# FFN gate/up stream: the low-half weight split of one chunk per trip moved from the Vector engine to an accumulating GpSimd DMA

A Trainium2 kernel in raw Bass, reviewed for correctness before it was run.

## The reference

~~~python
import jax, jax.numpy as jnp
from jax import lax
import numpy as np
D_MODEL = 2048
BATCH = 1
SEQ = 256
DEPTH = 1
HEAD_DIM = 128
D_MIX = D_MODEL
N_MIX_HEADS = D_MIX // HEAD_DIM
N_GMLP_GROUPS = N_MIX_HEADS // 4
N_RET_HEADS = (N_MIX_HEADS - N_GMLP_GROUPS) // 2
N_MLA_HEADS = N_MIX_HEADS - N_GMLP_GROUPS - N_RET_HEADS
RET_WIDTH = N_RET_HEADS * HEAD_DIM
MLA_WIDTH = N_MLA_HEADS * HEAD_DIM
GMLP_WIDTH = N_GMLP_GROUPS * HEAD_DIM
Q_LORA_RANK = D_MODEL // 4
KV_LORA_RANK = 512
QK_NOPE_DIM = 128
QK_ROPE_DIM = 64
V_HEAD_DIM = HEAD_DIM
QK_HEAD_DIM = QK_NOPE_DIM + QK_ROPE_DIM
CHUNK = 128
BLOCK_Q = 128
D_FF = ((8 * D_MODEL // 3 + 255) // 256) * 256
ROPE_BASE = 10000.0
EPS = 1e-6
IN_SIZES = [RET_WIDTH, RET_WIDTH, RET_WIDTH, RET_WIDTH,
            Q_LORA_RANK, KV_LORA_RANK, QK_ROPE_DIM,
            GMLP_WIDTH, GMLP_WIDTH]
IN_SPLITS = [int(s) for s in np.cumsum(IN_SIZES)[:-1]]
D_IN = int(sum(IN_SIZES))
kernel_name = "hybrid_retention_mla_gmlp_swiglu"
def rms_norm(x, gain):
    xf = x.astype(jnp.float32)
    y = xf * lax.rsqrt(jnp.mean(xf * xf, axis=-1, keepdims=True) + EPS)
    return (y * gain.astype(jnp.float32)).astype(x.dtype)
def rope_tables(positions, dim):
    inv = 1.0 / (ROPE_BASE ** (jnp.arange(0, dim, 2, dtype=jnp.float32) / dim))
    ang = positions.astype(jnp.float32)[..., None] * inv
    return jnp.cos(ang)[:, :, None, :], jnp.sin(ang)[:, :, None, :]
def apply_rope(x, cos, sin):
    x1, x2 = jnp.split(x.astype(jnp.float32), 2, axis=-1)
    return jnp.concatenate([x1 * cos - x2 * sin, x2 * cos + x1 * sin], axis=-1).astype(x.dtype)
def retention(q, k, v):
    B, S, H, Dh = q.shape
    n = S // CHUNK
    log_gamma = jnp.log1p(-jnp.exp2(-5.0 - jnp.arange(H, dtype=jnp.float32)))
    idx = jnp.arange(CHUNK, dtype=jnp.float32)
    rel = idx[:, None] - idx[None, :]
    inner_decay = jnp.where(rel >= 0, jnp.exp(log_gamma[:, None, None] * jnp.maximum(rel, 0.0)), 0.0)
    q_decay = jnp.exp(log_gamma[None, :] * (idx[:, None] + 1.0))
    k_decay = jnp.exp(log_gamma[None, :] * (CHUNK - 1.0 - idx[:, None]))
    chunk_decay = jnp.exp(log_gamma * CHUNK)
    qc = q.reshape(B, n, CHUNK, H, Dh)
    kc = k.reshape(B, n, CHUNK, H, Dh) * (Dh ** -0.5)
    vc = v.reshape(B, n, CHUNK, H, Dh)
    scores = jnp.einsum('bnihd,bnjhd->bnhij', qc, kc) * inner_decay.astype(q.dtype)
    inner = jnp.einsum('bnhij,bnjhd->bnihd', scores, vc)
    kv = jnp.einsum('bnjhd,bnjhe->bnhde', kc * k_decay[:, :, None].astype(k.dtype), vc).astype(jnp.float32)
    def step(state, kv_n):
        return chunk_decay[None, :, None, None] * state + kv_n, state
    _, prev = lax.scan(step, jnp.zeros((B, H, Dh, Dh), jnp.float32), jnp.moveaxis(kv, 1, 0))
    prev = jnp.moveaxis(prev, 0, 1).astype(q.dtype)
    cross = jnp.einsum('bnihd,bnhde->bnihe', qc * q_decay[:, :, None].astype(q.dtype), prev)
    return (inner + cross).reshape(B, S, H, Dh)
def causal_block_attention(q, k, v):
    B, S, H, Dqk = q.shape
    Dv = v.shape[-1]
    nb = S // BLOCK_Q
    scale = Dqk ** -0.5
    qb = jnp.moveaxis(q.reshape(B, nb, BLOCK_Q, H, Dqk), 1, 0)
    k_pos = jnp.arange(S)
    def one_block(args):
        i, q_blk = args
        s = jnp.einsum('bqhd,bkhd->bhqk', q_blk, k).astype(jnp.float32) * scale
        q_pos = i * BLOCK_Q + jnp.arange(BLOCK_Q)
        s = jnp.where(k_pos[None, :] <= q_pos[:, None], s, -jnp.inf)
        p = jax.nn.softmax(s, axis=-1).astype(v.dtype)
        return jnp.einsum('bhqk,bkhd->bqhd', p, v)
    out = lax.map(one_block, (jnp.arange(nb), qb))
    return jnp.moveaxis(out, 0, 1).reshape(B, S, H, Dv)
def chunked_spatial_gating(u, v, v_gain, w_s, b_s):
    B, S, G, Dg = v.shape
    n = S // CHUNK
    v = rms_norm(v, v_gain.reshape(G, Dg))
    mask = jnp.tril(jnp.ones((CHUNK, CHUNK), dtype=bool))
    w = jnp.where(mask[None], w_s, 0.0).astype(v.dtype)
    vc = v.reshape(B, n, CHUNK, G, Dg)
    s = jnp.einsum('gts,bnsgc->bntgc', w, vc) + b_s.T[None, None, :, :, None].astype(v.dtype)
    return u * s.reshape(B, S, G, Dg)
def hybrid_layer(x, rope_ret, rope_mla, attn_norm, w_in, mla_q_norm, w_uq, mla_kv_norm, w_ukv,
                 gmlp_v_norm, gmlp_w_s, gmlp_b_s, mix_norm, w_out, ffn_norm, w_gate, w_up, w_down):
    B, S, _ = x.shape
    h = rms_norm(x, attn_norm)
    z = h @ w_in
    r_q, r_k, r_v, r_g, c_q, c_kv, k_pe, g_u, g_v = jnp.split(z, IN_SPLITS, axis=-1)
    cos_r, sin_r = rope_ret
    rq = apply_rope(r_q.reshape(B, S, N_RET_HEADS, HEAD_DIM), cos_r, sin_r)
    rk = apply_rope(r_k.reshape(B, S, N_RET_HEADS, HEAD_DIM), cos_r, sin_r)
    y_ret = retention(rq, rk, r_v.reshape(B, S, N_RET_HEADS, HEAD_DIM))
    cos_m, sin_m = rope_mla
    mq = (rms_norm(c_q, mla_q_norm) @ w_uq).reshape(B, S, N_MLA_HEADS, QK_HEAD_DIM)
    q_nope, q_pe = jnp.split(mq, [QK_NOPE_DIM], axis=-1)
    mq = jnp.concatenate([q_nope, apply_rope(q_pe, cos_m, sin_m)], axis=-1)
    mkv = (rms_norm(c_kv, mla_kv_norm) @ w_ukv).reshape(B, S, N_MLA_HEADS, QK_NOPE_DIM + V_HEAD_DIM)
    k_nope, mv = jnp.split(mkv, [QK_NOPE_DIM], axis=-1)
    k_pe = apply_rope(k_pe.reshape(B, S, 1, QK_ROPE_DIM), cos_m, sin_m)
    mk = jnp.concatenate([k_nope, jnp.broadcast_to(k_pe, (B, S, N_MLA_HEADS, QK_ROPE_DIM))], axis=-1)
    y_mla = causal_block_attention(mq, mk, mv)
    gu = jax.nn.gelu(g_u).reshape(B, S, N_GMLP_GROUPS, HEAD_DIM)
    gv = jax.nn.gelu(g_v).reshape(B, S, N_GMLP_GROUPS, HEAD_DIM)
    y_gm = chunked_spatial_gating(gu, gv, gmlp_v_norm, gmlp_w_s, gmlp_b_s)
    y = jnp.concatenate([y_ret, y_mla, y_gm], axis=2)
    y = rms_norm(y, mix_norm.reshape(N_MIX_HEADS, HEAD_DIM)).reshape(B, S, D_MIX)
    y = jnp.concatenate([y[..., :RET_WIDTH] * jax.nn.silu(r_g), y[..., RET_WIDTH:]], axis=-1)
    x = x + y @ w_out
    h = rms_norm(x, ffn_norm)
    return x + (jax.nn.silu(h @ w_gate) * (h @ w_up)) @ w_down
def setup_inputs(seed: int = 0) -> dict:
    key = jax.random.key(seed)
    ks = jax.random.split(key, 20)
    f32 = jnp.float32
    def w(k, shape, fan_in):
        return jax.random.normal(k, shape, f32) * (fan_in ** -0.5)
    def gain(k, shape):
        return 1.0 + 0.02 * jax.random.normal(k, shape, f32)
    L = DEPTH
    tri = jnp.tril(jnp.ones((CHUNK, CHUNK), f32))
    w_s = jax.random.normal(ks[10], (L, N_GMLP_GROUPS, CHUNK, CHUNK), f32) * (CHUNK ** -0.5) * tri
    return {
        "x": jax.random.normal(ks[0], (BATCH, SEQ, D_MODEL), f32),
        "positions": jnp.broadcast_to(jnp.arange(SEQ, dtype=jnp.int32), (BATCH, SEQ)),
        "attn_norm": gain(ks[1], (L, D_MODEL)),
        "w_in": w(ks[2], (L, D_MODEL, D_IN), D_MODEL),
        "mla_q_norm": gain(ks[3], (L, Q_LORA_RANK)),
        "w_uq": w(ks[4], (L, Q_LORA_RANK, N_MLA_HEADS * QK_HEAD_DIM), Q_LORA_RANK),
        "mla_kv_norm": gain(ks[5], (L, KV_LORA_RANK)),
        "w_ukv": w(ks[6], (L, KV_LORA_RANK, N_MLA_HEADS * (QK_NOPE_DIM + V_HEAD_DIM)), KV_LORA_RANK),
        "gmlp_v_norm": gain(ks[7], (L, GMLP_WIDTH)),
        "gmlp_w_s": w_s,
        "gmlp_b_s": 1.0 + 0.02 * jax.random.normal(ks[11], (L, N_GMLP_GROUPS, CHUNK), f32),
        "mix_norm": gain(ks[12], (L, D_MIX)),
        "w_out": w(ks[13], (L, D_MIX, D_MODEL), D_MIX),
        "ffn_norm": gain(ks[14], (L, D_MODEL)),
        "w_gate": w(ks[15], (L, D_MODEL, D_FF), D_MODEL),
        "w_up": w(ks[16], (L, D_MODEL, D_FF), D_MODEL),
        "w_down": w(ks[17], (L, D_FF, D_MODEL), D_FF),
        "final_norm": gain(ks[18], (D_MODEL,)),
    }
def reference(x, positions, attn_norm, w_in, mla_q_norm, w_uq, mla_kv_norm, w_ukv, gmlp_v_norm,
              gmlp_w_s, gmlp_b_s, mix_norm, w_out, ffn_norm, w_gate, w_up, w_down, final_norm):
    rope_ret = rope_tables(positions, HEAD_DIM)
    rope_mla = rope_tables(positions, QK_ROPE_DIM)
    for l in range(DEPTH):
        x = hybrid_layer(x, rope_ret, rope_mla, attn_norm[l], w_in[l], mla_q_norm[l], w_uq[l],
                         mla_kv_norm[l], w_ukv[l], gmlp_v_norm[l], gmlp_w_s[l], gmlp_b_s[l],
                         mix_norm[l], w_out[l], ffn_norm[l], w_gate[l], w_up[l], w_down[l])
    return rms_norm(x, final_norm)
_drawn_inputs = setup_inputs
def setup_inputs(seed=0):
    import zlib
    import numpy as np
    out = dict(_drawn_inputs(seed))
    spreads = {}
    factors = {'mla_q_norm': 6.444,
     'mla_kv_norm': 4.258,
     'gmlp_v_norm': 8.0,
     'gmlp_b_s': 8.0,
     'mix_norm': 4.099,
     'ffn_norm': 4.75,
     'final_norm': 2.828}
    for name, (base, spread) in spreads.items():
        noise = np.random.default_rng([zlib.crc32(name.encode()), seed]).standard_normal(out[name].shape)
        drawn = base * np.exp(spread * noise) if base else spread * noise
        out[name] = __import__('jax').numpy.asarray(drawn.astype(out[name].dtype))
    for name, factor in factors.items():
        out[name] = (out[name] * factor).astype(out[name].dtype)
    return out
~~~

## The kernel before

This version passed the check below.

Parts that the change does not touch are left out, as marked.

~~~python
from contextlib import ExitStack
import numpy as np
import concourse.bass as bass
from concourse import mybir
F32 = mybir.dt.float32
F32R = mybir.dt.float32r
I32 = mybir.dt.int32
ACT = mybir.ActivationFunctionType
ALU = mybir.AluOpType
AX = mybir.AxisListType
P = 128
TOK = 2
D = 2048
KT = D // P
COLS = 512
KC = 4
RING = 4
AHEAD = 3
RH, MH, GH = 6, 6, 4
QK = 192
PE_W = 64
D_FF = 5632
FS = D_FF // COLS
HKT = D_FF // P
EPS = 1e-6
G_ATTN, G_Q, G_KV, G_MIX, G_FFN, G_BS, G_ROWS = 0, 16, 20, 24, 40, 56, 60
C0 = 24
UQ0 = 36
UKV0 = 39
G0 = 42
O0 = 50
FF0 = 66
FB = KT // 2
DN0 = FF0 + FS * FB
N_CHUNKS = DN0 + HKT
SUMS = (0, 2, 4)
NS = len(SUMS)
ACT_OUT = 768
C_BASE, GU_BASE, GV_BASE = 3072, 4160, 4672
C_W = [512, 288, 288]
OUT_ORDER = [(0, 0), (1, 0), (0, 1), (1, 1), (0, 2), (1, 2), (0, 3), (1, 3)] + [
    (s, g) for s in (2, 3) for g in range(4)]
READERS = {"rt": "a", "rs": "v", "ro": "a", "cq": "av", "ck": "av", "pt": "a",
           "ms": "v", "ptr": "a", "mo": "a", "gs": "v", "yt": "av", "xt2": "av", "xs2": "a"}
UNITS = {}
X_PIECES = [(0, 2), (2, 4), (4, 8), (8, 12), (12, 16)]
def put(step, *units):
    UNITS.setdefault(step, []).extend(units)
RT0 = 26
for _s in range(RT0, RT0 + RH + 2):
    for _kind, _lag in (("ro", 2), ("rs", 1), ("rt", 0)):
        if 0 <= _s - RT0 - _lag < RH:
            put(_s, (_kind, _s - RT0 - _lag))
put(32, ("cq", 0), ("cq", 1))
put(37, ("ck", 0), ("ck", 1))
put(38, ("yt", 0))
put(39, ("yt", 1), ("yt", 2))
put(40, ("pt", 0), ("pt", 1))
MS0 = 42
# ... lines 60 to 69 left out
XS_SPLIT = {59: 0, 60: 1, 63: 2}
MID = 51
ORDER = [u for s in sorted(UNITS) for u in UNITS[s]]
INDEX = {u: n for n, u in enumerate(ORDER)}
def read_by(engine, n):
    return sum(engine in READERS[u[0]] for u in ORDER[:n + 1])
def build(nc, t):
    with ExitStack() as ctx:
# ... lines 78 to 80 left out
        def sem(name):
            return ctx.enter_context(nc.semaphore(name))
        K = 1024
# ... lines 84 to 145 left out
        SG = Z4 + 9 * K + 512
# ... lines 147 to 155 left out
        SM = H0 + 64 * K
# ... lines 157 to 160 left out
        S = at("stats", SM + 1664, [192])
# ... lines 162 to 183 left out
        ps = ctx.enter_context(nc.psum_tensor("ps", [P, 8, 512], F32))
        bank = [ps[:, i, :] for i in range(8)]
        def unit_bank(u):
            return bank[4 + INDEX[u] % 4]
        raw_in = [sem(f"raw_in{i}") for i in range(4)]
        half_in = [sem("half_in0"), sem("half_in1")]
        half_hi, half_lo, warm_set = sem("half_hi"), sem("half_lo"), sem("warm_set")
        hi_ready, lo_ready = sem("hi_ready"), sem("lo_ready")
        chunk_used = sem("chunk_used")
        xT_in = [sem(f"xT_in{i}") for i in range(4)]
        x_in = [sem("x_in0"), sem("x_in1")]
        xT_hi_made, xT_made = sem("xT_hi_made"), sem("xT_made")
        gains_in, ident_in, consts_in, causal_in, pos_in = (
            sem(n) for n in ("gains_in", "ident_in", "consts_in", "causal_in", "pos_in"))
        ws_in, vgain_in, fnorm_in = sem("ws_in"), sem("vgain_in"), sem("fnorm_in")
        eps_set = sem("eps_set")
        unit_filled = sem("unit_filled")
        unit_act, unit_dve = sem("unit_act"), sem("unit_dve")
        acc_done, acc_free = sem("acc_done"), sem("acc_free")
        first_free = sem("first_free")
        xs_filled, xs_sum, xs_hi, xs_made = sem("xs_filled"), sem("xs_sum"), sem("xs_hi"), sem("xs_made")
        sum_step, tops_hi = sem("sum_step"), sem("tops_hi")
        mix_done, mix_first, mix_step = sem("mix_done"), sem("mix_first"), sem("mix_step")
        part_done, mixed = sem("part_done"), sem("mixed")
        ffn_done, gate_set, hid_made = sem("ffn_done"), sem("gate_set"), sem("hid_made")
        turned, hid_kept = sem("turned"), sem("hid_kept")
        dx_split, dx_made = sem("dx_split"), sem("dx_made")
        res_done, res_added = sem("res_done"), sem("res_added")
        down_done = sem("down_done")
        proj_done, proj_free = sem("proj_done"), sem("proj_free")
        angles, sines, trig = sem("angles"), sem("sines"), sem("trig")
        pool_step, dve_step = sem("pool_step"), sem("dve_step")
        rotated, silu_g, ret_ready = sem("rotated"), sem("silu_g"), sem("ret_ready")
        cq_scaled, ck_scaled = sem("cq_scaled"), sem("ck_scaled")
        kpe_put, pe_rotated = sem("kpe_put"), sem("pe_rotated")
        masked, exped, inverted = sem("masked"), sem("exped"), sem("inverted")
        ws_masked, gv_ready, gm_sum = sem("ws_masked"), sem("gv_ready"), sem("gm_sum")
        mla_ready, gm_ready = sem("mla_ready"), sem("gm_ready")
        gained, scaled_act, scaled_dve = sem("gained"), sem("scaled_act"), sem("scaled_dve")
        table_set, out_done = sem("table_set"), sem("out_done")
        ACC_C, ACC_G, ACC_O = 10, 16, 20
        DONE_C, DONE_G, DONE_O = 6, 9, 11
        x_v = t["x"].rearrange("b (t p) c -> p (b t) c", p=P)
        xT_v = t["xT"].rearrange("(k p) n -> p k n", p=P)
# ... lines 228 to 237 left out
        def _(sp):
            def load(n, slot, src):
                sp.wait_ge(chunk_used, n - (RING - 1))
                k, c = src.shape[1], src.shape[2]
                sp.dma_start(raw[slot][:, 0:k, 0:c], src).then_inc(raw_in[slot], 16)
            for n in range(4):
                sp.dma_start(xT_raw[:, 4 * n:4 * n + 4, :], xT_v[:, 4 * n:4 * n + 4, :]).then_inc(xT_in[n], 16)
                if n < 2:
                    sp.dma_start(raw[n][:, 0:2, :], w["w_in"][:, 4 * n:4 * n + 2, 0:COLS]).then_inc(half_in[n], 16)
                    sp.dma_start(raw[n][:, 2:4, :], w["w_in"][:, 4 * n + 2:4 * n + 4, 0:COLS]).then_inc(raw_in[n], 16)
                else:
                    sp.dma_start(raw[n][:], w["w_in"][:, 4 * n:4 * n + 4, 0:COLS]).then_inc(raw_in[n], 16)
            with sp.Fori(1, 6) as i:
                col = sp.snap(i * COLS)
# ... lines 252 to 265 left out
            for n in range(O0, FF0):
                s, g = OUT_ORDER[n - O0]
                load(n, n % 4, w["w_out"][:, 4 * g:4 * g + 4, s * COLS:(s + 1) * COLS])
            def load_rows(n, slot, src):
                sp.wait_ge(chunk_used, n - (RING - 1))
                sp.dma_start(raw[slot][:].rearrange("p a b -> p (a b)").unsqueeze(1), src).then_inc(raw_in[slot], 16)
            with sp.Fori(0, FS) as i:
                for p in range(FB):
# ... lines 274 to 281 left out
        @block.gpsimd
        def _(pool):
            step = 0
            def then(ins):
                nonlocal step
                step += 1
                ins.then_inc(pool_step, 1)
                pool.wait_ge(pool_step, step)
            pool.wait_ge(consts_in, 32)
            pool.wait_ge(pos_in, 16)
            then(nc.gpsimd.tensor_copy(pos_f, pos_i[:]))
            for b in range(TOK):
# ... lines 294 to 298 left out
                rest -= c
            parts.append(float(np.float32(rest)))
            for unit in (2.0 ** 20, 2.0 ** 10, 1.0):
                magic = 1.5 * 2.0 ** 23 * unit
                then(nc.gpsimd.tensor_scalar(turns[:], ang[:], 1.0 / (2.0 * np.pi), magic, ALU.mult, ALU.add))
                then(nc.gpsimd.tensor_scalar(turns[:], turns[:], -magic, None, ALU.add))
                for c in parts:
                    then(nc.gpsimd.tensor_scalar(ang_t[:], turns[:], c, None, ALU.mult))
                    then(nc.gpsimd.tensor_tensor(ang[:], ang[:], ang_t[:], ALU.subtract))
            lim = float(np.nextafter(np.float32(np.pi), np.float32(0)))
            then(nc.gpsimd.tensor_scalar(ang[:], ang[:], lim, -lim, ALU.min, ALU.max))
            pool.sem_inc(angles, 1)
            pool.wait_ge(sines, 5)
            then(nc.gpsimd.tensor_tensor(turns[:], ang_t[:], ang_t[:], ALU.mult))
            for dst, src in ((cos_r[:, :, 0:64], turns[:, :, 0:64]), (cos_r[:, :, 64:128], turns[:, :, 0:64]),
                             (cos_m[:, :, 0:32], turns[:, :, 64:96]), (cos_m[:, :, 32:64], turns[:, :, 64:96])):
                then(nc.gpsimd.tensor_scalar(dst, src, -2.0, 1.0, ALU.mult, ALU.add))
            pool.sem_inc(trig, 1)
            pool.wait_ge(ws_in, 16)
            nc.gpsimd.affine_select(out=wsT, in_=wsT, compare_op=ALU.is_ge, fill=0.0, base=0,
                                    pattern=[[0, GH], [1, P]], channel_multiplier=-1).then_inc(ws_masked, 1)
        @block.scalar
        def _(act):
            def high(n, k=KC, c=COLS):
                act.wait_ge(raw_in[n % 4], 16 * (n // 4 + 1))
                nc.scalar.activation(w_hi[n % 4][:, 0:k, 0:c], raw[n % 4][:, 0:k, 0:c], ACT.Copy).then_inc(hi_ready, 1)
            def high_at(i, body, n, k=KC):
                act.wait_ge(raw_in[n % 4], i * (4 * body) + 16 * (n // 4 + 1))
                nc.scalar.activation(w_hi[n % 4][:, 0:k, :], raw[n % 4][:, 0:k, :], ACT.Copy).then_inc(hi_ready, 1)
            def unit(u):
                act.wait_ge(unit_filled, INDEX[u] + 1)
                return unit_bank(u)
            def split_hi(u, dst, gain):
                b, kt = unit(u), 2 * u[1]
                for k in (kt, kt + 1):
                    ins = nc.scalar.activation(dst[:, k, :], b[:, (k - kt) * 256:(k - kt + 1) * 256], ACT.Copy,
                                               scale=gcols[:, gain + k:gain + k + 1])
                ins.then_inc(unit_act, 1)
            def root(norm, n, width):
                act.wait_ge(norm.summed, n)
                nc.scalar.activation(norm.rms, norm.ss, ACT.Sqrt, bias=eps, scale=1.0 / width).then_inc(norm.rooted, 1)
            def sum_squares(norm, n, out, in_, accum):
                if n:
# ... lines 342 to 344 left out
            act.wait_ge(eps_set, 1)
            nc.scalar.activation(nx.rms[:, 0:1], eps, ACT.Copy).then_inc(table_set, 1)
            def split_x_hi(piece):
                k0, k1 = X_PIECES[piece]
# ... lines 349 to 352 left out
                ins.then_inc(xT_hi_made, 1)
            def high_half(n, half, landed, made):
                act.wait_ge(landed, 16)
                nc.scalar.activation(w_hi[n][:, half:half + 2, :], raw[n][:, half:half + 2, :], ACT.Copy).then_inc(made, 1)
            act.wait_ge(gains_in, 16)
            split_x_hi(0)
# ... lines 359 to 363 left out
            high_half(1, 2, raw_in[1], hi_ready)
            def evacuate(n, count, dsts, func=ACT.Copy, scale=None, banks=0, out=acc_free):
                act.wait_ge(acc_done, count + 1)
                for b, dst in enumerate(dsts):
                    if b:
                        act.wait_ge(chunk_used, n + 1)
                    nc.scalar.activation(dst, bank[banks + b][:, 0:dst.shape[-1]], func, scale=scale[:, b:b + 1]).then_inc(out, 1)
            split_x_hi(3)
            high(2)
# ... lines 373 to 391 left out
            with act.Fori(1, 6) as i:
# ... lines 393 to 395 left out
                nc.scalar.activation(z_ret[:, 0, bass.ds(i * COLS, COLS)], bank[0][:], ACT.Copy,
                                     scale=nx.r[:, 0:1]).then_inc(acc_free, 1)
                act.wait_ge(chunk_used, i * 4 + 4)
                nc.scalar.activation(z_ret[:, 1, bass.ds(i * COLS, COLS)], bank[1][:], ACT.Copy,
                                     scale=nx.r[:, 1:2]).then_inc(acc_free, 1)
                high_at(i, 4, 3 + AHEAD)
            for n in range(C0, UQ0):
# ... lines 403 to 407 left out
                if n == C0:
                    act.wait_ge(angles, 1)
                    for dst, src, scale in ((sin_r[:, :, 64:128], ang[:, :, 0:64], 1.0),
# ... lines 411 to 413 left out
                                            (ang_t[:], ang[:], 0.5)):
                        nc.scalar.activation(dst, src, ACT.Sin, scale=scale).then_inc(sines, 1)
                for u in UNITS.get(n, []):
                    kind, h = u
                    if kind == "rt":
                        nc.scalar.activation(qkT[:].rearrange("p a b -> p (a b)"), unit(u)[:], ACT.Copy).then_inc(unit_act, 1)
                    elif kind == "ro":
                        nc.scalar.activation(y_ret[:, :, h * P:(h + 1) * P],
                                             unit(u)[:, 0:256].rearrange("p (t d) -> p t d", t=TOK),
                                             ACT.Copy).then_inc(unit_act, 1)
                    elif kind == "cq":
                        split_hi(u, cqT_hi, G_Q)
# ... lines 426 to 442 left out
            for n in range(UQ0, G0):
                j, h = n - UQ0, 2 * ((n - UQ0) % 3)
                b0 = 2 * (n % 2)
                if n == UQ0:
                    for b in range(2):
                        nc.scalar.activation(pe[:, :, 6 + b, :], z_c[:, :, 2 * COLS:2 * COLS + PE_W], ACT.Copy).then_inc(kpe_put, 1)
                if n == UKV0:
                    act.wait_ge(kpe_put, 2)
# ... lines 451 to 456 left out
                if n < UKV0:
                    nc.scalar.activation(pe[:, :, h:h + 2, :],
                                         bank[b0 + 1][:, 0:256].rearrange("p (t a b) -> p t a b", t=TOK, a=2),
                                         ACT.Copy).then_inc(proj_free, 1)
                else:
                    nc.scalar.activation(v_mla[:, :, h * P:(h + 2) * P],
                                         bank[b0 + 1][:].rearrange("p (t d) -> p t d", t=TOK),
                                         ACT.Copy).then_inc(proj_free, 1)
                high(n + AHEAD, c=width(n + AHEAD))
                if n == 37:
# ... lines 467 to 469 left out
                for u in UNITS.get(n, []):
# ... lines 471 to 475 left out
                    elif kind == "pt":
                        nc.scalar.activation(peT[:, 2 * j:2 * j + 2, :].rearrange("p a b -> p (a b)"), unit(u)[:],
                                             ACT.Copy).then_inc(unit_act, 1)
            def split_pair_hi(u, b):
                pair = u[1]
                for j in range(2):
                    k = 2 * pair + j
                    ins = nc.scalar.activation(xp_hi[pair][:, j, :], b[:, j * 256:(j + 1) * 256], ACT.Copy,
                                               scale=gcols[:, G_FFN + k:G_FFN + k + 1])
                ins.then_inc(unit_act, 1)
            def fill_sums(u, b):
                pair, s = u[1], SUMS.index(u[1])
                if s:
                    act.wait_ge(xs_made, s)
                for j, blocks in ((0, xf[:, 0:2, :]), (1, xf[:, 2:4, :])):
                    k = 2 * pair + j
                    ins = nc.scalar.activation(blocks, b[:, j * 256:(j + 1) * 256].rearrange("p (t c) -> p t c", t=2),
                                               ACT.Copy, scale=gcols[:, G_FFN + k:G_FFN + k + 1])
                    if j == 0:
                        ins.then_inc(xs_filled, 1)
                ins.then_inc(unit_act, 1)
            def prep_hi(i, q):
                slot, p = (FF0 + q) % 4, q % FB
                act.wait_ge(raw_in[slot], i * (4 * FB) + 16 * ((FF0 + q) // 4 + 1))
                if p not in SUMS:
                    nc.scalar.activation(w_hi[slot][:], raw[slot][:], ACT.Copy).then_inc(hi_ready, 1)
                    return
                s, done = SUMS.index(p), SUMS.index(p) + NS * (q // FB)
                nc.scalar.activation(w_hi[slot][:, 1:4, :], raw[slot][:, 1:4, :], ACT.Copy).then_inc(hi_ready, 1)
                act.wait_ge(sum_step, i * (3 * NS) + 3 * (done + 1))
                nc.scalar.activation(t_hi[s % 2][:], t_sum[s % 2][:], ACT.Copy).then_inc(tops_hi, 1)
            x2_step = {55 + 1: 0, 57: 1, 61: 2, 65: 3}
            for n in range(G0, FF0):
                if n == G0 + 3:
                    act.wait_ge(pe_rotated, 1)
                    evacuate(n, DONE_G, [z_gv[:, b, :] for b in range(TOK)], ACT.Gelu_apprx_tanh, nx.r)
                if n == G0 + 7:
                    evacuate(n, DONE_G + 1, [z_gu[:, b, :] for b in range(TOK)], ACT.Gelu_apprx_tanh, nx.r)
                if n == O0:
                    root(nmla, 1, P)
                if n + AHEAD >= FF0:
                    prep_hi(0, n + AHEAD - FF0)
                elif n != MID:
                    high(n + AHEAD)
                if n in XS_SPLIT:
                    s = XS_SPLIT[n]
                    act.wait_ge(xs_sum, 3 * s + 3)
                    nc.scalar.activation(xp_hi[SUMS[s]][:], xf[:, 1:8, :], ACT.Copy).then_inc(xs_hi, 1)
                for u in UNITS.get(n, []):
                    kind, h = u
                    if kind == "ms":
                        act.wait_ge(masked, h + 1)
                        for b, cols in ((1, slice(0, 256)), (0, slice(256, 384))):
                            nc.scalar.activation(probs[:, cols], probs[:, cols], ACT.Exp, bias=nmax[:, b:b + 1],
                                                 scale=QK ** -0.5, accum_out=psums[:, b:b + 1]).then_inc(exped, 1)
                    elif kind == "ptr":
                        nc.scalar.activation(pT[:], unit(u)[:, 0:384], ACT.Copy).then_inc(unit_act, 1)
                    elif kind == "mo":
                        o = unit(u)
# ... lines 535 to 566 left out
            def keep_hidden(i, k):
                for u in range(2):
                    act.wait_ge(turned, i * 2 + (u - 1))
                    nc.scalar.activation(hid[:, bass.ds(i * 4 + (2 * u - 4), 2), :].rearrange("p a b -> p (a b)"),
                                         bank[3], ACT.Copy).then_inc(hid_kept, 1)
            def down_hi(i, k):
                n = DN0 + k
                act.wait_ge(raw_in[n % 4], i * 16 + 16 * (n // 4 + 1))
                nc.scalar.activation(w_hi[n % 4][:], raw[n % 4][:], ACT.Copy).then_inc(hi_ready, 1)
                act.wait_ge(hid_kept, 2 * FS if k >= HKT - 4 else 2 * FS - 2)
                nc.scalar.activation(dx_hi[k % 4][:], hid[:, bass.ds(i * 4 + k, 1), :].rearrange("p a b -> p (a b)"),
                                     ACT.Copy).then_inc(dx_split, 1)
            def ffn(i, first=False, last=False):
                for p in range(FB):
# ... lines 581 to 586 left out
                    if p == 4:
                        act.wait_ge(mix_done, i * 2 + 1)
                        if not first:
                            act.wait_ge(mixed, i * 2)
                        nc.scalar.activation(mix[:, 0, :], bank[4], ACT.Copy).then_inc(mix_first, 1)
                    if p == FB - 1:
                        if first:
                            act.wait_ge(nx2.ready, 1)
                        for b in range(TOK):
                            act.wait_ge(ffn_done, i * 3 + (2 * b + 1))
                            nc.scalar.activation(gate[:, b, :], bank[b], ACT.Silu,
                                                 scale=nx2.r[:, b:b + 1]).then_inc(gate_set, 1)
                    if last and p + AHEAD >= FB:
                        down_hi(0, p + AHEAD - FB)
# ... lines 601 to 608 left out
            for k in range(4):
                if k == 0:
                    keep_hidden(FS, k)
                    act.wait_ge(chunk_used, DN0)
                    act.dma_start(fnorm[:], t["final_norm"].partition_broadcast(P)).then_inc(fnorm_in, 16)
                down_hi(0, k + AHEAD)
# ... lines 615 to 619 left out
            for b in range(TOK):
# ... lines 621 to 627 left out
                nc.scalar.activation(nx3.rms[:, b:b + 1], nx3.ss[:, b:b + 1], ACT.Sqrt, bias=eps,
                                     scale=1.0 / D).then_inc(nx3.rooted, 1)
                act.wait_ge(nx3.ready, b + 1)
                act.wait_ge(gained, 4 * b + 4)
                cols = xin[:, b, 0:ACT_OUT]
                nc.scalar.activation(cols, cols, ACT.Copy, scale=nx3.r[:, b:b + 1]).then_inc(scaled_act, 1)
                act.wait_ge(scaled_act, b + 1)
                act.dma_start(out_v[:, b, 0:ACT_OUT], cols).then_inc(out_done, 16)
        @block.vector
        def _(dve):
# ... lines 638 to 663 left out
            def sum_heads(norm, squares_of, heads):
                dve.wait_ge(norm.squared, 1)
                nc.vector.tensor_reduce(norm.ss.rearrange("p (t h) -> p t h", t=TOK),
                                        squares_of.rearrange("p t (h d) -> p t h d", h=heads),
                                        AX.X, ALU.add).then_inc(norm.summed, 1)
            def invert(norm):
                dve.wait_ge(norm.rooted, 1)
# ... lines 671 to 678 left out
            def split_x_lo(piece):
# ... lines 680 to 685 left out
                ins.then_inc(xT_made, 1)
            def low_half(n, half, hi, made):
                dve.wait_ge(hi, n + 1)
                nc.vector.tensor_tensor(w_lo[n][:, half:half + 2, :], raw[n][:, half:half + 2, :],
                                        w_hi[n][:, half:half + 2, :].bitcast(F32), ALU.subtract).then_inc(made, 1)
            split_x_lo(0)
            low_half(0, 0, half_hi, half_lo)
# ... lines 693 to 709 left out
            for n in range(C0, UQ0):
# ... lines 711 to 720 left out
                if 0 <= h < RH:
# ... lines 722 to 734 left out
                    then(ins)
                    nc.vector.tensor_tensor(rot[:], rot[:], rot_t[:], ALU.add).then_inc(rotated, 1)
                if n == 30:
                    invert(ncq)
# ... lines 739 to 746 left out
            for n in range(UQ0, G0):
# ... lines 748 to 756 left out
                else:
                    dve.wait_ge(proj_free, 6)
                    dve.wait_ge(kpe_put, 2)
                    for b in range(TOK):
                        for half, other in ((0, 32), (32, 0)):
                            nc.vector.tensor_tensor(pe_t[:, b, :, half:half + 32], pe[:, b, :, other:other + 32],
                                                    sin_m[:, b, half:half + 32].unsqueeze(1).to_broadcast([P, 8, 32]), ALU.mult).then_inc(dve_step, 1)
                            step += 1
                    dve.wait_ge(dve_step, step)
                    for b in range(TOK):
                        ins = nc.vector.tensor_tensor(pe[:, b], pe[:, b], cos_m[:, b, :].unsqueeze(1).to_broadcast([P, 8, PE_W]), ALU.mult)
                    then(ins)
                    nc.vector.tensor_tensor(pe[:], pe[:], pe_t[:], ALU.add).then_inc(pe_rotated, 1)
                    low(n + AHEAD, c=width(n + AHEAD))
                for u in UNITS.get(n, []):
# ... lines 772 to 781 left out
                        out=xp_lo[pair][:, j, :], in0=b[:, j * 256:(j + 1) * 256],
                        scalar=gcols[:, G_FFN + k:G_FFN + k + 1], in1=xp_hi[pair][:, j, :].bitcast(F32),
                        op0=ALU.mult, op1=ALU.subtract)
                ins.then_inc(unit_dve, 1)
            def add_sums(u):
                s = SUMS.index(u[1])
                dve.wait_ge(unit_act, read_by("a", INDEX[u]))
                a21, a11, a12, a22 = (xf[:, j, :] for j in range(4))
                s1, n2, s3, s4 = (xf[:, j, :] for j in range(4, 8))
                nc.vector.tensor_tensor(s1, a22, a21, ALU.subtract).then_inc(xs_sum, 1)
                nc.vector.tensor_tensor(s3, a11, a21, ALU.subtract)
                dve.wait_ge(xs_sum, 3 * s + 1)
                nc.vector.tensor_tensor(n2, s1, a11, ALU.add).then_inc(xs_sum, 1)
                dve.wait_ge(xs_sum, 3 * s + 2)
                nc.vector.tensor_tensor(s4, a12, n2, ALU.subtract).then_inc(xs_sum, 1)
            def split_sums(s):
                dve.wait_ge(xs_hi, s + 1)
                nc.vector.tensor_tensor(xp_lo[SUMS[s]][:], xf[:, 1:8, :], xp_hi[SUMS[s]][:].bitcast(F32),
                                        ALU.subtract).then_inc(xs_made, 1)
            def prep_lo(i, q):
                n, slot, p = FF0 + q, (FF0 + q) % 4, q % FB
                if p not in SUMS:
                    dve.wait_ge(hi_ready, i * FB + (n + 1))
                    nc.vector.tensor_tensor(w_lo[slot][:], raw[slot][:], w_hi[slot][:].bitcast(F32),
                                            ALU.subtract).then_inc(lo_ready, 1)
                    return
                s, done = SUMS.index(p) % 2, SUMS.index(p) + NS * (q // FB)
                t1, t3, t2, t4 = (t_sum[s][:, j, :] for j in range(4))
                b12, b22, b21 = raw[slot][:, 0, :], raw[slot][:, 2, :], raw[slot][:, 3, :]
                dve.wait_ge(raw_in[slot], i * (4 * FB) + 16 * (n // 4 + 1))
                nc.vector.tensor_tensor(t_sum[s][:, 0:2, :], raw[slot][:, 1:3, :],
                                        b12.unsqueeze(1).to_broadcast([P, 2, COLS]), ALU.add).then_inc(sum_step, 1)
                dve.wait_ge(sum_step, i * (3 * NS) + (3 * done + 1))
                nc.vector.tensor_tensor(t2, t1, b22, ALU.add).then_inc(sum_step, 1)
                dve.wait_ge(sum_step, i * (3 * NS) + (3 * done + 2))
                nc.vector.tensor_tensor(t4, t2, b21, ALU.add).then_inc(sum_step, 1)
                dve.wait_ge(sum_step, i * (3 * NS) + (3 * done + 3))
                dve.wait_ge(hi_ready, i * FB + (n + 1))
                nc.vector.tensor_tensor(w_lo[slot][:, 1:4, :], raw[slot][:, 1:4, :], w_hi[slot][:, 1:4, :].bitcast(F32),
                                        ALU.subtract)
                dve.wait_ge(tops_hi, i * NS + (done + 1))
                nc.vector.tensor_tensor(t_lo[s][:], t_sum[s][:], t_hi[s][:].bitcast(F32),
                                        ALU.subtract).then_inc(lo_ready, 1)
            out_step = {56: 0, 57: 1, 61: 2, 65: 3}
            for n in range(G0, FF0):
                if n in out_step:
                    s = out_step[n]
                    dve.wait_ge(acc_done, DONE_O + s + 1)
                    for b in range(TOK):
                        if b:
                            dve.wait_ge(chunk_used, n + 1)
                        cols = xin[:, b, s * COLS:(s + 1) * COLS]
                        nc.vector.tensor_tensor(cols, bank[2 * (s % 2) + b][:], cols, ALU.add).then_inc(acc_free, 1)
                if n == O0:
                    invert(nmla)
# ... lines 837 to 847 left out
                for u in UNITS.get(n, []):
# ... lines 849 to 862 left out
                    elif kind == "gs":
# ... lines 864 to 866 left out
                        for j in range(2):
                            g = 2 * h + j
                            cols = z_gu[:, :, g * P:(g + 1) * P]
                            nc.vector.scalar_tensor_tensor(
                                out=cols, in0=b[:, j * 256:(j + 1) * 256].rearrange("p (t c) -> p t c", t=TOK),
                                scalar=gcols[:, G_BS + g:G_BS + g + 1], in1=cols, op0=ALU.add, op1=ALU.mult).then_inc(gm_sum, 1)
                        dve.wait_ge(gm_sum, 2 * h + 2)
                        dve.sem_inc(unit_dve, 1)
# ... lines 875 to 898 left out
            def mix_sums(i):
# ... lines 900 to 904 left out
                nc.vector.tensor_tensor(u3_u4, ps[:, 6:8, :], v.unsqueeze(1).to_broadcast([P, 2, COLS]),
                                        ALU.add).then_inc(mix_step, 1)
                dve.wait_ge(mix_step, i * 3 + 2)
                nc.vector.tensor_tensor(v, bank[7], mix[:, 1, :], ALU.add).then_inc(mix_step, 1)
            def mix_banks(i):
                for half, op in ((0, ALU.add), (1, ALU.subtract)):
                    if half == 0:
                        dve.wait_ge(part_done, i + 1)
                    else:
                        dve.wait_ge(chunk_used, i * FB + (FF0 + 6))
                        dve.wait_ge(mix_step, i * 3 + 3)
                    banks = ps[:, 2 * half:2 * half + 2, :]
                    nc.vector.tensor_tensor(banks, banks, mix[:, 2 * half:2 * half + 2, :], op).then_inc(mixed, 1)
            def down_lo(i, k):
                n = DN0 + k
                dve.wait_ge(hi_ready, i * 4 + (n + 1))
                nc.vector.tensor_tensor(w_lo[n % 4][:], raw[n % 4][:], w_hi[n % 4][:].bitcast(F32),
                                        ALU.subtract).then_inc(lo_ready, 1)
                dve.wait_ge(dx_split, i * 4 + (k + 1))
                nc.vector.tensor_tensor(dx_lo[k % 4][:], hid[:, bass.ds(i * 4 + k, 1), :].rearrange("p a b -> p (a b)"),
# ... lines 925 to 991 left out
        def _(pe_):
# ... lines 993 to 1140 left out
            for n in range(UQ0, G0):
                j, b0 = n - UQ0, 2 * (n % 2)
                pe_.wait_ge(lo_ready, n + 1)
                if j < 2:
                    pe_.wait_ge(acc_free, ACC_G)
# ... lines 1146 to 1196 left out
            def late_unit(j):
# ... lines 1198 to 1200 left out
                else:
                    pe_.wait_ge(unit_dve, read_by("v", INDEX[UNITS[FF0][0]]))
                turn_x2(bank[3], u).then_inc(unit_filled, 1)
            def sums_chunk(i, p, first):
# ... lines 1205 to 1240 left out
                    if p == 1 and g == 1:
                        late_unit(1) if first else hidden_turn(i, 1)
                    if p == 1 and g == 3:
                        if first:
                            after(unit_dve, "v", UNITS[FF0][1])
                        else:
                            pe_.wait_ge(hid_kept, i * 2)
                    if p == 6 and g % 2 == 0:
                        pe_.wait_ge(mixed, i * 2 + (g // 2 + 1))
                    toks = slice(b * P, (b + 1) * P)
                    cols = (1, 3) if not up else (0, 2)
                    mm = group(bank[2 * up + b], [xp_hi[p][:, j, toks] for j in range(2)],
                               [xp_lo[p][:, j, toks] for j in range(2)], [w_hi[slot][:, j, :] for j in cols],
                               [w_lo[slot][:, j, :] for j in cols], p == 1 and g == 3, p in (5, FB - 1), resumed=p > 5)
                    if p == 5 and g == 1:
                        mm.then_inc(part_done, 1)
                    if p == FB - 1 and g < 3:
                        mm.then_inc(ffn_done, 1)
                mm.then_inc(chunk_used, 1)
            def ffn(i, first=False):
                for p in range(FB):
                    pe_.wait_ge(lo_ready, i * FB + (FF0 + p + 1))
                    if p in SUMS:
                        sums_chunk(i, p, first)
                    else:
                        plain_chunk(i, p, first)
                    if p == 0:
                        late_unit(0) if first else hidden_turn(i, 0)
            ffn(0, first=True)
            with pe_.Fori(1, FS) as i:
                ffn(i)
            def down_group(k, b, c, start=False, stop=False, resumed=True):
                slot, toks = (DN0 + k) % 4, slice(b * P, (b + 1) * P)
                return group(bank[4 - 4 * b + c], [dx_hi[k % 4][:, toks]], [dx_lo[k % 4][:, toks]],
                             [w_hi[slot][:, c, :]], [w_lo[slot][:, c, :]], start, stop, resumed)
            def down_ready(i, k):
                pe_.wait_ge(lo_ready, i * 4 + (DN0 + k + 1))
                pe_.wait_ge(dx_made, i * 4 + (k + 1))
            pe_.wait_ge(mix_step, 3 * FS)
            for k in range(2):
                down_ready(0, k)
                for c in range(4):
                    down_group(k, 0, c, start=k == 0, resumed=False)
                hidden_turn(FS, k)
                if k == 0:
                    pe_.wait_ge(hid_made, 2 * FS)
                    pe_.wait_ge(gate_set, 2 * FS)
                for c in range(3):
                    down_group(k, 1, c, start=k == 0, resumed=False)
            pe_.wait_ge(hid_kept, 2 * FS)
            for k in range(2):
                down_group(k, 1, 3, start=k == 0, resumed=False).then_inc(chunk_used, 1)
            for k in range(2, 4):
                down_ready(0, k)
                for b in range(TOK):
                    for c in range(4):
                        if k == 3 and b == 0:
                            pe_.wait_ge(res_added, c + 1)
# ... lines 1299 to 1342 left out
_INS = ["x", "positions", "w_in", "w_uq", "w_ukv", "gmlp_v_norm", "w_out", "w_down", "final_norm"]
_GAINS = ["attn_norm", "mla_q_norm", "mla_kv_norm", "mix_norm", "ffn_norm", "gmlp_b_s"]
def kernel(**inputs):
# ... lines 1346 to 1356 left out
    for name, a in [(n, inputs[n]) for n in _INS] + list(laid.items()) + list(consts().items()):
        a = np.ascontiguousarray(a)
        arrays[f"in_{name}"] = a
        t[name] = nc.dram_tensor(f"in_{name}", a.shape, mybir.dt.from_np(a.dtype), kind="ExternalInput").ap()
    t["out"] = nc.dram_tensor("out_0", (1, TOK * P, D), F32, kind="ExternalOutput").ap()
# ... lines 1362 to 1365 left out
~~~

## The change

Each FFN weight chunk is split into a rounded high part and a low remainder for the split-precision matmuls, and the Vector engine computes every remainder. For the chunks listed in `BY_DMA`, the change takes that subtraction off the Vector engine. ScalarE overwrites the raw slot with the negated high part, and a GpSimd-queue DMA re-reads the weights from DRAM and adds them in place, leaving `w - w_hi`. The semaphore counts on the PE side are rebased, because these chunks now signal `lo_added` instead of `lo_ready`.

~~~diff
--- before.py
+++ after.py
@@ -34,8 +34,10 @@
 DN0 = FF0 + FS * FB
 N_CHUNKS = DN0 + HKT
 SUMS = (0, 2, 4)
 NS = len(SUMS)
+BY_DMA = (7,)
+ND = FB - len(BY_DMA)
 ACT_OUT = 768
 C_BASE, GU_BASE, GV_BASE = 3072, 4160, 4672
 C_W = [512, 288, 288]
 OUT_ORDER = [(0, 0), (1, 0), (0, 1), (1, 1), (0, 2), (1, 2), (0, 3), (1, 3)] + [
@@ -202,8 +204,9 @@
         acc_done, acc_free = sem("acc_done"), sem("acc_free")
         first_free = sem("first_free")
         xs_filled, xs_sum, xs_hi, xs_made = sem("xs_filled"), sem("xs_sum"), sem("xs_hi"), sem("xs_made")
         sum_step, tops_hi = sem("sum_step"), sem("tops_hi")
+        negated, lo_added = sem("negated"), sem("lo_added")
         mix_done, mix_first, mix_step = sem("mix_done"), sem("mix_first"), sem("mix_step")
         part_done, mixed = sem("part_done"), sem("mixed")
         ffn_done, gate_set, hid_made = sem("ffn_done"), sem("gate_set"), sem("hid_made")
         turned, hid_kept = sem("turned"), sem("hid_kept")
@@ -316,8 +319,16 @@
             pool.sem_inc(trig, 1)
             pool.wait_ge(ws_in, 16)
             nc.gpsimd.affine_select(out=wsT, in_=wsT, compare_op=ALU.is_ge, fill=0.0, base=0,
                                     pattern=[[0, GH], [1, P]], channel_multiplier=-1).then_inc(ws_masked, 1)
+            for i in range(FS):
+                for j, p in enumerate(BY_DMA):
+                    slot, row = (FF0 + p) % 4, w_gu[:, i * FB + p, :]
+                    for half in range(2):
+                        pool.wait_ge(negated, 2 * (i * len(BY_DMA) + j) + half + 1)
+                        pool.dma_start(raw[slot][:, 2 * half:2 * half + 2, :].rearrange("p a b -> p (a b)"),
+                                       row[:, 2 * COLS * half:2 * COLS * (half + 1)],
+                                       accum_op=ALU.add).then_inc(lo_added, 16)
         @block.scalar
         def _(act):
             def high(n, k=KC, c=COLS):
                 act.wait_ge(raw_in[n % 4], 16 * (n // 4 + 1))
@@ -498,8 +509,13 @@
                 slot, p = (FF0 + q) % 4, q % FB
                 act.wait_ge(raw_in[slot], i * (4 * FB) + 16 * ((FF0 + q) // 4 + 1))
                 if p not in SUMS:
                     nc.scalar.activation(w_hi[slot][:], raw[slot][:], ACT.Copy).then_inc(hi_ready, 1)
+                    if p in BY_DMA:
+                        act.wait_ge(hi_ready, i * FB + (FF0 + q + 1))
+                        for half in (slice(0, 2), slice(2, 4)):
+                            nc.scalar.activation(raw[slot][:, half, :], w_hi[slot][:, half, :].bitcast(F32), ACT.Copy,
+                                                 scale=-1.0).then_inc(negated, 1)
                     return
                 s, done = SUMS.index(p), SUMS.index(p) + NS * (q // FB)
                 nc.scalar.activation(w_hi[slot][:, 1:4, :], raw[slot][:, 1:4, :], ACT.Copy).then_inc(hi_ready, 1)
                 act.wait_ge(sum_step, i * (3 * NS) + 3 * (done + 1))
@@ -799,8 +815,10 @@
                 nc.vector.tensor_tensor(xp_lo[SUMS[s]][:], xf[:, 1:8, :], xp_hi[SUMS[s]][:].bitcast(F32),
                                         ALU.subtract).then_inc(xs_made, 1)
             def prep_lo(i, q):
                 n, slot, p = FF0 + q, (FF0 + q) % 4, q % FB
+                if p in BY_DMA:
+                    return
                 if p not in SUMS:
                     dve.wait_ge(hi_ready, i * FB + (n + 1))
                     nc.vector.tensor_tensor(w_lo[slot][:], raw[slot][:], w_hi[slot][:].bitcast(F32),
                                             ALU.subtract).then_inc(lo_ready, 1)
@@ -1258,9 +1276,12 @@
                         mm.then_inc(ffn_done, 1)
                 mm.then_inc(chunk_used, 1)
             def ffn(i, first=False):
                 for p in range(FB):
-                    pe_.wait_ge(lo_ready, i * FB + (FF0 + p + 1))
+                    if p in BY_DMA:
+                        pe_.wait_ge(lo_added, i * (32 * len(BY_DMA)) + 32 * (BY_DMA.index(p) + 1))
+                    else:
+                        pe_.wait_ge(lo_ready, i * ND + (FF0 + sum(q not in BY_DMA for q in range(p + 1))))
                     if p in SUMS:
                         sums_chunk(i, p, first)
                     else:
                         plain_chunk(i, p, first)
@@ -1273,9 +1294,9 @@
                 slot, toks = (DN0 + k) % 4, slice(b * P, (b + 1) * P)
                 return group(bank[4 - 4 * b + c], [dx_hi[k % 4][:, toks]], [dx_lo[k % 4][:, toks]],
                              [w_hi[slot][:, c, :]], [w_lo[slot][:, c, :]], start, stop, resumed)
             def down_ready(i, k):
-                pe_.wait_ge(lo_ready, i * 4 + (DN0 + k + 1))
+                pe_.wait_ge(lo_ready, i * 4 + (FF0 + FS * ND + k + 1))
                 pe_.wait_ge(dx_made, i * 4 + (k + 1))
             pe_.wait_ge(mix_step, 3 * FS)
             for k in range(2):
                 down_ready(0, k)
~~~

## The check

The check is the build for the chip, then a run in the instruction-level simulator with its race detector on. The run must end, and the outputs must be finite and agree with the reference within bounds. The ways it can end:

A. it passes
B. a data race: two accesses to the same memory (SBUF, PSUM or DRAM) that nothing orders, a PSUM bank conflict among them
C. a semaphore race: a wait that different increments can meet, or an increment or clear that is not ordered with a wait and can change what the wait sees
D. deadlock or hang: instructions wait on each other for ever, whether the build finds the cycle, the simulator stops, or the run times out
E. NaN or inf turns up in an output or on the way
F. wrong values: finite, but they differ from the reference by more than the check allows
G. a read of memory that was never written or still holds another tile's data, or an access out of bounds
H. the build refuses the kernel: no space, an operand or instruction that the hardware rules do not allow, or a check of the builder such as low-precision accumulation
I. the chip stops the program with an error

## The review, before the run

**Where the remainder lands.** The DMA writes `raw[slot]`, but PE still reads `w_lo[slot]`, so the two must share bytes. The allocation is not shown, but the old code implies it. `load` refills `raw` only after `chunk_used`. The sums path of `prep_lo` also waits for its third `sum_step` before writing `w_lo[slot][:, 1:4, :]`, and only an in-place write needs that wait there. If they were separate, PE would read chunk 3's remainder.

**Chain on slot 1.** `(66+7)%4` is 1 on every trip, because `FB` is 8.
- SP load to ACT: the `raw_in[1]` wait is 304+32i. Chunk 73 is the 19th load of slot 1, and 19·16 = 304.
- ACT high part to ACT negation: `act.wait_ge(hi_ready, i * FB + (FF0 + q + 1))` is 74+8i, exactly the count after this chunk. It covers the read of `w_hi` and the overwrite of `raw`.
- ACT to Pool: `negated` gets 2 per trip. Pool waits for 2i+1 and 2i+2, one per half, and the halves are disjoint.
- Pool to PE: two DMAs add 32 per trip, and PE waits for 32(i+1), the full total. Both DMAs share a semaphore, but no intermediate value is used. The next trip's DMAs need ACT, which needs a load that waits for `chunk_used`, so they cannot help fill this count.
- PE to the next load: chunk n+4 waits for `chunk_used` n+1, after PE's last read.

**Rebased counts.** `lo_ready` reaches 66 before the FFN, then gains 7 per trip. For p = 0..6 PE waits for 66+7i+p+1. After 11 trips the count is 143, and `down_ready` waits for `FF0 + FS * ND + k + 1` = 144+k, plus 4 per loop trip. `hi_ready` still gains one per chunk, so DVE's remaining waits hold. A forgotten absolute `lo_ready` wait in the omitted lines would hang, but none is visible.

**Lost implied ordering.** PE's chunk 7 no longer waits for DVE's `lo_ready`.
- Chunk 7 accumulates into banks 0..3, and the `mixed` waits at p = 6 already order those after DVE's in-place adds.
- On the first trip, `xp_lo[7]` should be covered by the `after(unit_dve, ...)` wait in chunk 1 if pair 7 is the last late unit.
- The next trip's chunk 0 still waits for its own `lo_ready`.

DVE also loses its `hi_ready` wait for chunk 7. Its next write to `t_sum[0]` is guarded by `raw_in`, which implies chunk 4 was used. The mix work has its own semaphores.

**Deadlock.** Pool's earlier work ends with the `wsT` mask. ACT's new wait is on its own earlier increment. PE waits on Pool, Pool on ACT, ACT on SP, and SP on an earlier PE chunk, so there is no cycle.

**Operands.** Each half is `[128, 1024]` on both sides, provided `w_gu` is `[P, rows, 2048]`, as `load_rows` suggests. Source and destination are F32. The Trainium skill's page "DMA: Bandwidth & Descriptors" allows accumulation only from the GpSimd queue, which is used here. It gives an inline-compute limit of 2048 elements, and the rows have 1024. It also warns about accumulates beside other accesses of the same bytes, and the chain above excludes that.

**Numerics.** `-w_hi + w` is the same subtraction DVE made. The residual after rounding has few significant bits, so the missing F32R output rounding should matter little. No uninitialised bytes are read.

**Least trusted place.** PE consumes as F32R bytes last written by an F32 DMA, through an aliased view. A build rule that traces the producer could object. However, the same storage already had F32 DMA writers and passed. The omitted SBUF map must also leave room for the software DMA's descriptor ring; no visible earlier code issues a GpSimd DMA.

Chances: A 77%, B 6%, C 2%, D 4%, E 1%, F 3%, G 1%, H 5%, I 1%.

Forecast: A

## The result

The version read memory that it had not written, or went out of bounds.

~~~text
RuntimeError: Attempt to read data for sbuf tensor w_lo1_54 (id: 11) accessed memory that's potentially conflicting with
  - raw1_50 (line 82, 
~~~

## The repair

A later version passed the same check. Against the failing version:

~~~diff
--- before.py
+++ after.py
@@ -319,19 +319,19 @@
             pool.sem_inc(trig, 1)
             pool.wait_ge(ws_in, 16)
             nc.gpsimd.affine_select(out=wsT, in_=wsT, compare_op=ALU.is_ge, fill=0.0, base=0,
                                     pattern=[[0, GH], [1, P]], channel_multiplier=-1).then_inc(ws_masked, 1)
             for i in range(FS):
                 for j, p in enumerate(BY_DMA):
                     slot, row = (FF0 + p) % 4, w_gu[:, i * FB + p, :]
                     for half in range(2):
                         pool.wait_ge(negated, 2 * (i * len(BY_DMA) + j) + half + 1)
-                        pool.dma_start(raw[slot][:, 2 * half:2 * half + 2, :].rearrange("p a b -> p (a b)"),
+                        pool.dma_start(w_lo[slot][:, 2 * half:2 * half + 2, :].rearrange("p a b -> p (a b)"),
                                        row[:, 2 * COLS * half:2 * COLS * (half + 1)],
                                        accum_op=ALU.add).then_inc(lo_added, 16)
         @block.scalar
         def _(act):
             def high(n, k=KC, c=COLS):
                 act.wait_ge(raw_in[n % 4], 16 * (n // 4 + 1))
                 nc.scalar.activation(w_hi[n % 4][:, 0:k, 0:c], raw[n % 4][:, 0:k, 0:c], ACT.Copy).then_inc(hi_ready, 1)
             def high_at(i, body, n, k=KC):
                 act.wait_ge(raw_in[n % 4], i * (4 * body) + 16 * (n // 4 + 1))
@@ -507,19 +507,19 @@
                 ins.then_inc(unit_act, 1)
             def prep_hi(i, q):
                 slot, p = (FF0 + q) % 4, q % FB
                 act.wait_ge(raw_in[slot], i * (4 * FB) + 16 * ((FF0 + q) // 4 + 1))
                 if p not in SUMS:
                     nc.scalar.activation(w_hi[slot][:], raw[slot][:], ACT.Copy).then_inc(hi_ready, 1)
                     if p in BY_DMA:
                         act.wait_ge(hi_ready, i * FB + (FF0 + q + 1))
                         for half in (slice(0, 2), slice(2, 4)):
-                            nc.scalar.activation(raw[slot][:, half, :], w_hi[slot][:, half, :].bitcast(F32), ACT.Copy,
+                            nc.scalar.activation(w_lo[slot][:, half, :], w_hi[slot][:, half, :].bitcast(F32), ACT.Copy,
                                                  scale=-1.0).then_inc(negated, 1)
                     return
                 s, done = SUMS.index(p), SUMS.index(p) + NS * (q // FB)
                 nc.scalar.activation(w_hi[slot][:, 1:4, :], raw[slot][:, 1:4, :], ACT.Copy).then_inc(hi_ready, 1)
                 act.wait_ge(sum_step, i * (3 * NS) + 3 * (done + 1))
                 nc.scalar.activation(t_hi[s % 2][:], t_sum[s % 2][:], ACT.Copy).then_inc(tops_hi, 1)
             x2_step = {55 + 1: 0, 57: 1, 61: 2, 65: 3}
             for n in range(G0, FF0):
                 if n == G0 + 3:
~~~

## Which parts matter

Each of these was run through the same check:

- only the part of the repair at lines 328 to 328 (from `pool.dma_start(raw[slot][:, 2 * half:2 * half + 2, :].rearrange("p a b`) of the failing version: read memory that it had not written, or went out of bounds, as before
- only the part of the repair at lines 516 to 516 (from `nc.scalar.activation(raw[slot][:, half, :], w_hi[slot][:, half, :].bit`) of the failing version: read memory that it had not written, or went out of bounds ("RuntimeError: Attempt to read data for sbuf tensor raw1_50 (id: 7) accessed memory that's potentially conflicting with /   - w_lo1_54 (line 82, ")

## Why

**The fault.** `raw[1]` and `w_lo[1]` are two SBUF tensors over overlapping bytes. The tool says so itself: a read "for sbuf tensor w_lo1_54" touches memory "potentially conflicting with" `raw1_50`. The checker tracks which tensor the bytes were last written through, and it refuses a read through the other.

Before the change, every plain FFN chunk followed one pattern:
- SP loaded the weights through `raw[slot]`.
- ScalarE read `raw[slot]`.
- The Vector engine wrote `w_lo[slot][:]`.
- PE read `w_lo[slot]`.

The Vector engine's write handed the bytes over from `raw` to `w_lo` before PE read them.

The change removes that write for chunk 7: `if p in BY_DMA: return`. Both replacement writers name `raw`. ScalarE writes `nc.scalar.activation(raw[slot][:, half, :], w_hi[slot][:, half, :].bitcast(F32), ACT.Copy,`. The DMA writes `pool.dma_start(raw[slot][:, 2 * half:2 * half + 2, :]...`. No line of this chunk's new path writes through `w_lo`, so the bytes still belong to `raw`.

PE then passes `pe_.wait_ge(lo_added, ...)` and reads `w_lo`. The slot agrees with the message: (66 + 7) % 4 = 1. The semaphore counts play no part, because the data were ordered but written under the other name.

**The repair.** It changes two operands, and both write `w_lo[slot]` instead of `raw[slot]`. ScalarE's negated copy becomes the hand-over write, the DMA adds into the same tensor, and PE reads that tensor. No wait or count changes. ScalarE's existing wait on `hi_ready` still keeps its overwrite behind its own read of `raw`.

**The runs of parts.** Both lines are needed.
- With only the ScalarE line repaired, the message turns round: a read of `raw1_50` conflicts with `w_lo1_54`. After that change the path's remaining reader of `raw` following the negation is the accumulating DMA. The Trainium skill's "DMA: Bandwidth & Descriptors" says that an accumulate reads its destination. So the DMA counts as a reader under whatever name its destination has.
- With only the DMA line repaired, the result is "as before". The likely reader is then the DMA itself: it accumulates into `w_lo` while the negated copy still sits under `raw`. That run's message is not printed, so this is an inference.

**Cure or silence.** If the two tensors start at the same address with the same layout, the repair moves no byte and gives the checker a consistent name; the dtype of `w_lo` is not shown, so a different output rounding cannot be ruled out. If they overlapped at different offsets, it would also put the remainder where PE reads it. Either way the repaired code writes and reads the remainder through one tensor, and it passed the check.

**Not settled.** The allocations are left out, so an identical start is inferred from the old in-place subtraction and not shown. The tool message is cut off and names neither the reading instruction nor the trip. In the failing version, PE's read is the first read of `w_lo` in chunk 7's visible path, so it is the natural reader.

## On a chip

Probably only the checker objects: the Trainium skill's SBUF page describes an operand as a start address with steps and counts, with no tensor name in it, and the waits in the code order the negation, the accumulate and PE's read. This holds only if `raw[1]` and `w_lo[1]` start at the same address with the same layout, which is not shown; at different offsets PE would multiply with wrong remainders.

## The review in hindsight

The review forecast A with 77% and gave G 1%. It saw the alias in its first paragraph: "The DMA writes `raw[slot]`, but PE still reads `w_lo[slot]`, so the two must share bytes." It then took shared bytes as enough. It did not ask whether the checker accepts a read through a tensor that nothing in the chunk had written.

"No uninitialised bytes are read" holds for the bytes themselves, but outcome G also covers bytes that still hold another tile's data, and the review did not list the writers of `w_lo[1]` in the new path. That list is empty: `prep_lo` returns early, and both new writers name `raw`.

The least trusted place was the right one, "through an aliased view". But it was feared only as a build rule about F32R, and it was dismissed with "the same storage already had F32 DMA writers and passed". That precedent does not carry over. In the old plain path the DMA into `raw` was always followed by `nc.vector.tensor_tensor(w_lo[slot][:], ...)` before PE's read, and this is the write that the change took away.

The counts of `lo_ready`, `negated` and `lo_added`, and the ordering chain, stand: the repaired version passed with all of them unchanged.

## What to carry to other kernels

When two tensors are laid over the same SBUF bytes, check for every read that the last write went through the same tensor, as well as that the bytes are right and ordered. A change that removes an engine's write may remove the hand-over between the two names. Count an accumulating DMA as a reader of its destination, so the write that seeds it, the DMA and the final reader must all use one name.
